# A change to a kernel

A Trainium2 kernel in raw Bass. Each change is traced through the code before it is run; then its result is given, and at the end why.

## The inputs

From the reference program:

~~~python
D_MODEL = 2048
BATCH = 1
SEQ = 512
DEPTH = 2
CHUNK = 64
N_MEM = 256
N_EVEN = (DEPTH + 1) // 2
N_ODD = DEPTH // 2
EPS = 1e-6
A_HEADS = 8
A_HEAD_DIM = 128
A_WIDTH = A_HEADS * A_HEAD_DIM
A_CONV = 4
B_HEADS = 8
B_QK_DIM = 64
B_QK_WIDTH = B_HEADS * 2 * B_QK_DIM
B_V_DIM = 2 * B_QK_DIM
B_WIDTH = B_HEADS * B_V_DIM
Q_BLOCK = 128
ROPE_THETA = 10000.0
C_WIDTH = D_MODEL
C_CONV = 3
M_HEADS = 4
M_HEAD_DIM = 128
M_WIDTH = M_HEADS * M_HEAD_DIM
AB_SIZES = (3 * A_WIDTH, A_WIDTH, A_HEADS, A_HEADS, B_QK_WIDTH, B_QK_WIDTH, B_WIDTH, B_WIDTH)
AB_IN = 4 * A_WIDTH + 2 * A_HEADS + 2 * B_QK_WIDTH + 2 * B_WIDTH
AB_OUT = A_WIDTH + B_WIDTH
kernel_name = 'hybrid_gdn_diffattn_shortconv_trunk'
_drawn_inputs = setup_inputs
def setup_inputs(seed: int = 0) -> dict:
    key = jax.random.key(seed)
    ks = jax.random.split(key, 22)
    f32 = jnp.float32
    def normal(k, shape, scale):
        return jax.random.normal(k, shape, f32) * scale
    def gain(k, shape):
        return 1.0 + normal(k, shape, 0.05)
    dt = jnp.exp(jax.random.uniform(ks[10], (N_EVEN, A_HEADS), f32, math.log(1e-3), math.log(1e-1)))
    return {
        'x': normal(ks[0], (BATCH, SEQ, D_MODEL), 1.0),
        'mem': normal(ks[1], (BATCH, N_MEM, D_MODEL), 1.0),
        'norm_pre': gain(ks[2], (DEPTH, D_MODEL)),
        'norm_post': gain(ks[3], (DEPTH, D_MODEL)),
        'xattn_norm_pre': gain(ks[4], (DEPTH, D_MODEL)),
        'xattn_norm_post': gain(ks[5], (DEPTH, D_MODEL)),
        'mem_norm': gain(ks[6], (DEPTH, D_MODEL)),
        'ab_w_in': normal(ks[7], (N_EVEN, D_MODEL, AB_IN), D_MODEL ** -0.5),
        'a_conv': normal(ks[8], (N_EVEN, A_CONV, 3 * A_WIDTH), A_CONV ** -0.5),
        'a_A_log': jnp.log(jax.random.uniform(ks[9], (N_EVEN, A_HEADS), f32, 1.0, 16.0)),
        'a_dt_bias': jnp.log(jnp.expm1(dt)),
        'a_out_norm': gain(ks[11], (N_EVEN, A_HEAD_DIM)),
        'b_lambda': normal(ks[12], (N_EVEN, 4, B_QK_DIM), 0.1),
        'b_out_norm': gain(ks[13], (N_EVEN, B_V_DIM)),
        'ab_w_out': normal(ks[14], (N_EVEN, AB_OUT, D_MODEL), AB_OUT ** -0.5),
        'c_w_in': normal(ks[15], (N_ODD, D_MODEL, 4 * C_WIDTH), D_MODEL ** -0.5),
        'c_conv': normal(ks[16], (N_ODD, C_CONV, C_WIDTH), C_CONV ** -0.5),
        'c_w_out': normal(ks[17], (N_ODD, C_WIDTH, D_MODEL), C_WIDTH ** -0.5),
        'm_w_q': normal(ks[18], (DEPTH, D_MODEL, 2 * M_WIDTH), D_MODEL ** -0.5),
        'm_w_kv': normal(ks[19], (DEPTH, D_MODEL, 2 * M_WIDTH), D_MODEL ** -0.5),
        'm_w_o': normal(ks[20], (DEPTH, M_WIDTH, D_MODEL), M_WIDTH ** -0.5),
    }
def setup_inputs(seed=0):
    import zlib
    import numpy as np
    out = dict(_drawn_inputs(seed))
    spreads = {}
    factors = {}
    for name, (base, spread) in spreads.items():
        noise = np.random.default_rng([zlib.crc32(name.encode()), seed]).standard_normal(out[name].shape)
        drawn = base * np.exp(spread * noise) if base else spread * noise
        out[name] = jnp.asarray(drawn.astype(out[name].dtype))
    for name, factor in factors.items():
        out[name] = (out[name] * factor).astype(out[name].dtype)
    return out
~~~

## The kernel

This version passes the check below. Parts that the changes do not touch are left out, as marked.

~~~python
import concourse.bass as bass
import concourse.mybir as mybir
import math
from contextlib import ExitStack
import numpy as np
F32, F32R = mybir.dt.float32, mybir.dt.float32r
ALU, ACT, AX = mybir.AluOpType, mybir.ActivationFunctionType, mybir.AxisListType
P = 128
T, D, MEM = 512, 2048, 256
KT = D // P
TT = T // P
EPS = 1e-6
HEADS, HD = 8, 128
QK = 64
MH = 4
# ... lines 16 to 24 left out
C_KV, P_KV = C_AB + 16 * AB_ITERS, P_AB + 4 * AB_ITERS
C_OUT0, P_OUT0 = C_KV + 32, P_KV + 8
C_Q0, P_Q0 = C_OUT0 + 32, P_OUT0 + 8
C_O0, P_O0 = C_Q0 + 16, P_Q0 + 4
C_C, P_C = C_O0 + 8, P_O0 + 8
C_OUT1, P_OUT1 = C_C + 128, P_C + 32
C_Q1, P_Q1 = C_OUT1 + 32, P_OUT1 + 8
# ... lines 32 to 43 left out
for _name, _width in (("norm_pre", 2 * KT), ("norm_post", 2 * KT), ("x_pre", 2 * KT), ("x_post", 2 * KT),
                      ("mem_norm", 2 * KT), ("a_conv", 24 * 4), ("c_conv", 16 * 3), ("a_norm", 1),
# ... lines 46 to 49 left out
class Steps:
    def __init__(self, sem, book):
        self.sem, self.book, self.n, self.i = sem, book, 0, 0
    def round(self, i):
        self.n, self.i = 0, i
    def did(self, name=None):
        self.n += 1
        if name is not None:
            self.book[name] = self.n
        self.book["/"] = max(self.book.get("/", 0), self.n)
        return self.sem, 1
    def __call__(self, name, i=0):
        return self.sem, i * self.book.get("/", 0) + self.book.get(name, 1)
    def last(self):
        return self.sem, self.i * self.book.get("/", 0) + self.n
def spread(n_hops, first, last):
    return [first + (k * (last - first)) // max(n_hops - 1, 1) for k in range(n_hops)]
D_HOPS = (["ss", "rows", "tr", "dk", "qb", "p0"] + [f"{x}{s}" for s in range(1, 6) for x in ("p", "y")]
          + ["uw"] + [f"{x}{c}" for c in range(T // CH) for x in ("r", "s")] + ["fs", "fb"])
B_HOPS = ["vt"]
for _h in "01":
    B_HOPS += ["a" + _h + "0"] + [f"{x}{_h}{t + (x == 'a')}" for t in range(TT) for x in ("a", "b")]
    B_HOPS += ["fs" + _h, "fb" + _h]
C_HOPS = [f"{x}{h}" for h in range(MH) for x in "sto"]
def weighted(names, first, last, weights):
    at_, total = [0.0], sum(weights.get(n, weights.get(n[0], 1.0)) for n in names[:-1])
    for n in names[:-1]:
        at_.append(at_[-1] + weights.get(n, weights.get(n[0], 1.0)))
# ... lines 78 to 84 stand in the diff
        split(c0 + AHEAD.index(k) + 1)
def hops_at(names, slots, lo, hi):
    return [n for n, s in zip(names, slots) if lo <= s < hi]
def build(nc, books, dram):
    ctx = ExitStack()
    with ctx:
        sb = lambda name, width, dt=F32: ctx.enter_context(nc.sbuf_tensor(name, [P, width], dt))
        sem = lambda name: ctx.enter_context(nc.semaphore(name))
        steps = lambda name: Steps(sem(name), books.setdefault(name, {}))
        X = sb("residual", KT * T)
        H_hi, H_lo = sb("input_hi", KT * T, F32R), sb("input_lo", KT * T, F32R)
# ... lines 96 to 101 left out
        gate_hi, gate_lo = sb("gate_hi", KT * 16, F32R), sb("gate_lo", KT * 16, F32R)
        work_w = 17000
        work = sb("work", work_w)
        acc = [ctx.enter_context(nc.psum_tensor(f"acc{n}", [P, T], F32)) for n in range(4)]
        m01 = ctx.enter_context(nc.psum_tensor("m01", [P, 2, T], F32))
        m23 = ctx.enter_context(nc.psum_tensor("m23", [P, 2, T], F32))
        start_banks = [acc[2][:, :], acc[3][:, :], m23[:, 0, :], m23[:, 1, :]]
# ... lines 109 to 125 left out
        def wk(n, start=None):
            start = wk.end if start is None else start
            wk.end = start + n
            assert wk.end <= work_w, wk.end
            return work[:, start:start + n]
        x_tok, sq_junk, norm_buf, gate_w = wk(TT * D, 0), wk(D), wk(2 * T), wk(KT * 16)
        lam_in = wk(4 * QK)
        qc, kc, vc, tanh_t = wk(2 * T, 0), wk(2 * T), wk(2 * T), wk(2 * T)
        side = wk.end
# ... lines 135 to 143 left out
        assert wk.end <= kv_at
# ... lines 145 to 147 left out
        Y, acc_sq, cq, cz = wk(KT * T, 0), wk(T), wk(MH * T), wk(MH * T)
        assert wk.end <= kv_at
# ... lines 150 to 159 left out
        xt = lambda k: X[:, bass.ds(k * T, T)]
        yt = lambda k: Y[:, bass.ds(k * T, T)]
        mem_g = lambda H, l, g: H[:, (l * 8 + g) * T:(l * 8 + g + 1) * T]
        mem_h = lambda H, l, k: H[:, l * KT * MEM + k * MEM:l * KT * MEM + (k + 1) * MEM]
# ... lines 164 to 168 left out
        hi_ready, lo_ready, chunk_used = sem("hi_ready"), sem("lo_ready"), sem("chunk_used")
        acc_free, z_tanh = sem("acc_free"), sem("z_tanh")
        const_set = sem("const_set")
        SM, SA, SV, SG = steps("start_mm"), steps("start_act"), steps("start_vec"), steps("start_pool")
        EA, EV = steps("evac_act"), steps("evac_vec")
        GM, GA, GV, GG = steps("delta_mm"), steps("delta_act"), steps("delta_vec"), steps("delta_pool")
        BM, BA, BV, BG = steps("attn_mm"), steps("attn_act"), steps("attn_vec"), steps("attn_pool")
        MM, MA, MV, MG = steps("mem_mm"), steps("mem_act"), steps("mem_vec"), steps("mem_pool")
        OA, OG = steps("outproj_act"), steps("outproj_pool")
        ZA, ZV = steps("split_act"), steps("split_vec")
# ... lines 179 to 185 stand in the diff
        def _(sp):
            sp.dma_start(const[:, :], dram["constants"][:, 0:RESIDENT_W]).then_inc(params_in, 16)
            sp.dma_start(par[:, :], dram["parameters"]).then_inc(params_in, 16)
            for t in range(TT):
                sp.dma_start(x_tok[:, t * D:(t + 1) * D], dram["x"][t * P:(t + 1) * P, :]).then_inc(x_in[t], 16)
            sp.dma_start(gate_w.rearrange("p (k n) -> p k n", n=16),
                         dram["ab_w_in"].rearrange("(k p) n -> p k n", p=P)[:, :, 4096:4096 + 16]).then_inc(gate_in, 16)
            sp.dma_start(lam_in, dram["lambda"]).then_inc(gate_in, 16)
            def load(w, col, g, kt0):
                if g >= RAW_SLOTS:
                    sp.wait_ge(lo_ready, g - RAW_SLOTS + 1)
                c = g % RAW_SLOTS
                src = w.rearrange("(k p) n -> p k n", p=P)[:, kt0:kt0 + 4, bass.ds(col, 256)]
                sp.dma_start(raw[:, c * CW:(c + 1) * CW].rearrange("p (k n) -> p k n", k=4), src)\
# ... lines 200 to 203 left out
            for it in range(AB_ITERS):
                i = it % 4
                for j, sec in enumerate((3072, 0, 1024, 2048)):
                    if it == 5 and j == 3:
                        sp.wait_ge(*GA("end", 3))
                        for m in range(2):
                            sp.dma_start(mem_tok[:, m * D:(m + 1) * D], dram["mem"][m * P:(m + 1) * P, :])\
                                .then_inc(mem_in[m], 16)
                    load_pair(dram["ab_w_in"], (AB_B if it >= 4 else 0) + sec + 256 * i, C_AB + 16 * it + 4 * j)
                    if it == 0 and j == 0:
                        for k in range(KT):
                            sp.wait_ge(*SA(f"copy{k}"))
                            sp.dma_start(dram["spill"][k], xt(k)).then_inc(spilled, 16)
# ... lines 217 to 219 left out
            for n in range(8):
                load_pair(dram["ab_w_out"], 256 * n, C_OUT0 + 4 * n)
                if n == 0:
                    for k in range(KT):
                        sp.wait_ge(*ZV(f"lo{k}"))
                        sp.dma_start(xt(k), dram["spill"][k]).then_inc(reloaded, 16)
# ... lines 226 to 230 left out
            cross_loads(0)
            for n in range(8):
                for j, sec in enumerate((0, 2, 1, 3)):
                    load_pair(dram["c_w_in"], sec * D + 256 * n, C_C + 16 * n + 4 * j)
            for n in range(8):
                load_pair(dram["c_w_out"], 256 * n, C_OUT1 + 4 * n)
# ... lines 237 to 243 stand in the diff
        @block.scalar
        def _(act):
            is_split = set()
            def split(g):
                if g >= CHUNKS or g in is_split:
                    return
                is_split.add(g)
                c, s = g % RAW_SLOTS, g % SPLIT_SLOTS
                act.wait_ge(raw_in[c], 16 * (g // RAW_SLOTS + 1))
                if g >= SPLIT_SLOTS:
                    act.wait_ge(chunk_used, g - SPLIT_SLOTS + 1)
                act.activation(w_hi[:, s * CW:(s + 1) * CW], raw[:, c * CW:(c + 1) * CW], ACT.Copy)\
                    .then_inc(hi_ready, 1)
# ... lines 257 to 263 left out
            split(0)
            act.wait_ge(gate_in, 32)
            act.activation(gate_hi[:, :], gate_w, ACT.Copy).then_inc(*SA.did("gate_hi"))
            def start_high(k):
                act.wait_ge(*SV(f"norm{k}"))
                act.activation(H_hi[:, k * T:(k + 1) * T], norm_buf[:, (k % 2) * T:(k % 2 + 1) * T], ACT.Copy)\
                    .then_inc(*SA.did(f"hi{k}"))
                split_ahead(split, k, C_AB)
            for k in range(KT):
                act.wait_ge(*SM(f"tr{k}"))
                act.activation(xt(k), start_banks[k % 4], ACT.Copy).then_inc(*SA.did(f"copy{k}"))
                if k:
                    start_high(k - 1)
            start_high(KT - 1)
# ... lines 278 to 291 left out
            def delta(name, i):
                if name == "begin":
                    GA.round(i)
# ... lines 295 to 311 left out
                elif name[0] == "p" and name != "p0":
                    act.wait_ge(*GM(name, i))
                    act.activation(prod, flat(m01), ACT.Copy).then_inc(*GA.did(name))
                elif name == "uw":
                    act.wait_ge(*GM("uw", i))
                    act.activation(u_tok, flat(m01), ACT.Copy).then_inc(*GA.did("u"))
                    act.activation(w_t, flat(m23), ACT.Copy).then_inc(*GA.did("w"))
                elif name == "s7":
                    act.wait_ge(*GM("s7", i))
                    act.activation(prod, flat(m23), ACT.Copy).then_inc(*GA.did())
                    act.activation(inv, flat(m23), ACT.Square).then_inc(*GA.did("o"))
                elif name == "end":
                    act.wait_ge(*GV("end", i))
                    act.activation(coef, minus_half[:, 0:1], ACT.Copy).then_inc(*GA.did("end"))
            def attn(name, i):
                if name in ("begin", "begin_k"):
                    src, tag = (kc, "rk") if name == "begin_k" else (qc, "rq")
                    if tag == "rk":
                        act.wait_ge(*BV("rq", i))
# ... lines 331 to 337 left out
                elif name == "vt":
                    act.wait_ge(*BM("vt", i))
                    act.activation(v_tok, flat(m01), ACT.Copy).then_inc(*BA.did("v"))
                elif name[0] == "a":
# ... lines 342 to 346 left out
                    if t < TT:
                        n = (t + 1) * P
                        act.wait_ge(*BV(f"nm{h}{t}", i))
# ... lines 350 to 353 left out
                elif name in ("b03", "b13"):
                    act.wait_ge(*BM(name, i))
                    act.activation(o_sb, M[3], ACT.Copy).then_inc(*BA.did())
                    act.activation(o_sq, M[3], ACT.Square).then_inc(*BA.did(f"o{name[1]}"))
            def tanh_z(it):
                pair = P_AB + 4 * it
                act.wait_ge(chunk_used, done_at(pair))
# ... lines 361 to 364 left out
                for n in range(2):
                    act.activation(tanh_t[:, n * T:(n + 1) * T], acc[2 * (pair % 2) + n][:, :], ACT.Tanh, scale=0.5)\
# ... lines 367 to 378 left out
            def mem_rows(m):
                act.wait_ge(*MG("pow"))
                o = slice(m * D, (m + 1) * D)
                act.activation(mem_tok[:, o], mem_tok[:, o], ACT.Copy, scale=t2[:, m:m + 1]).then_inc(*MA.did(f"n{m}"))
            def mem_high(l, g):
                if g == 0:
                    act.wait_ge(chunk_used, C_KV - 2 if l == 0 else C_KV)
                act.wait_ge(*MV(f"m{l}{g}"))
                act.activation(mem_g(H_hi, l, g), mem_scaled[g % 2][:, :], ACT.Copy).then_inc(*MA.did(f"hi{l}{g}"))
            for it in range(AB_ITERS):
                reply, i = (delta, it - 1) if it <= 4 else (attn, it - 5)
                for c in range(16):
                    split(C_AB + 16 * it + c + 1)
# ... lines 392 to 399 left out
                    if c == 2:
                        EA.round(it)
# ... lines 402 to 411 left out
                    if it:
# ... lines 413 to 416 left out
                        names, slots = (D_HOPS, D_SLOTS) if it <= 4 else (B_HOPS, B_SLOTS)
                        for k in range(4):
                            for name in hops_at(names, slots, 4 * c + k, 4 * c + k + 1):
                                reply(name, i)
                            if it == 7 and c >= 14:
                                mem_high(0, 4 * (c - 14) + k)
                        if c == 15 and it <= 4:
                            reply("end", i)
# ... lines 425 to 430 stand in the diff
                    if 1 <= c <= 2:
                        mem_high(1, 4 * (c - 1) + k)
                if c in (0, 3):
# ... lines 434 to 447 stand in the diff
                    if n:
                        act.wait_ge(*OG(f"a{2 * n + j - 2}", r))
                    act.activation(sqt[:, j * T:(j + 1) * T], yt(2 * n + j), ACT.Square)\
                        .then_inc(*OA.did(f"s{2 * n + j}"))
            def out_phase(r, c0, p0, per):
                OA.round(r)
                for n in range(8):
                    for c in range(per):
                        split(c0 + per * n + c + 1)
# ... lines 457 to 459 left out
            def norm(r):
                NA.round(r)
                split((C_Q0, C_C, C_Q1)[r] + 1)
                gain = ("x_pre", "norm_pre", "x_pre")[r]
                layer = (0, 1, 1)[r]
                for k in range(KT):
                    act.wait_ge(*NG(f"x{k}", r))
                    act.activation(H_hi[:, k * T:(k + 1) * T], xt(k), ACT.Copy, scale=pcol(gain, layer * KT + k))\
                        .then_inc(*NA.did(f"hi{k}"))
                    act.activation(yt(k), xt(k), ACT.Square).then_inc(*NA.did(f"sq{k}"))
                    split_ahead(split, k, (C_Q0, C_C, C_Q1)[r])
            def cross(l):
                CA.round(l)
# ... lines 473 to 476 left out
                def outputs(n):
                    act.wait_ge(chunk_used, LAYERS_Q[l] + 13)
                    for h in (2 * n, 2 * n + 1):
                        act.wait_ge(*CV(f"y{h}", l))
                        act.activation(H_hi[:, h * T:(h + 1) * T], cq[:, h * T:(h + 1) * T], ACT.Copy)\
                            .then_inc(*CA.did(f"hi{h}"))
                for c in range(16):
                    split(LAYERS_Q[l] + c + 1)
                    for name in hops_at(C_HOPS, C_SLOTS, 4 * c, 4 * c + 4):
# ... lines 486 to 492 left out
                        elif name[0] == "t":
                            act.wait_ge(*CM(name, l))
                            act.activation(cpt, flat(m23), ACT.Copy).then_inc(*CA.did(f"t{h}"))
                        else:
                            act.wait_ge(*CM(name, l))
                            act.activation(cq[:, h * T:(h + 1) * T], M[0], ACT.Copy, scale=0.5)\
                                .then_inc(*CA.did(f"o{h}"))
                    if c == 13:
                        gate(0)
                    if c == 15:
# ... lines 503 to 509 stand in the diff
            out_phase(1, C_O0, P_O0, 1)
            norm(1)
            def conv_tanh(n):
                pair = P_C + 4 * n + 3
                for j in range(2):
                    act.wait_ge(acc_free, 2 * pair + j + 1)
                    act.activation(uu[:, j * T:(j + 1) * T], bb[:, j * T:(j + 1) * T], ACT.Tanh, scale=0.5)\
                        .then_inc(*VA.did(f"z{j}"))
            for n in range(8):
                for c in range(16):
                    split(C_C + 16 * n + c + 1)
                    if n and c == 0:
# ... lines 522 to 533 stand in the diff
                for t in range(n):
                    last = pe.matmul(out(t), col(t).broadcast_to([P, P]), ident, start=True, stop=True)
                return last
            def chunk(g, pair, kt0, last_kt, width=T, hi=None, lo=None, ready=None, between=None):
                s = g % SPLIT_SLOTS
                hi = hi or (lambda k: H_hi[:, k * T:(k + 1) * T])
                lo = lo or (lambda k: H_lo[:, k * T:(k + 1) * T])
# ... lines 541 to 543 left out
                for k in range(4):
# ... lines 545 to 547 left out
                    for j in range(2):
                        o = s * CW + k * 256 + j * P
                        out = acc[2 * (pair % 2) + j][:, 0:width]
                        pe.matmul(out, w_hi[:, o:o + P], hi(kt), start=kt == 0, stop=False)
                        pe.matmul(out, w_hi[:, o:o + P], lo(kt), start=False, stop=False)
                        last = pe.matmul(out, w_lo[:, o:o + P], hi(kt), start=False, stop=kt == last_kt)
                    if k == 3:
                        last.then_inc(chunk_used, 1)
# ... lines 556 to 560 left out
            def start_transposes(k):
                if k >= 4:
                    pe.wait_ge(*SA(f"hi{k - 4}"))
# ... lines 564 to 574 left out
            def gates(step):
                if step == 0:
                    pe.wait_ge(*SV("gate_lo"))
                    pe.wait_ge(*SV("rs"))
                    for k in range(KT):
                        x, g = slice(k * T, (k + 1) * T), slice(k * 16, (k + 1) * 16)
                        pe.matmul(M[1][0:16, :], gate_hi[:, g], H_hi[:, x], start=k == 0, stop=False)
                        pe.matmul(M[1][0:16, :], gate_hi[:, g], H_lo[:, x], start=False, stop=False)
                        last = pe.matmul(M[1][0:16, :], gate_lo[:, g], H_hi[:, x], start=False, stop=k == KT - 1)
# ... lines 584 to 595 left out
            def delta(name, i):
# ... lines 597 to 632 left out
                elif name == "p0":
                    pe.wait_ge(*GG("c0", i))
# ... lines 635 to 687 left out
            def attn(name, i):
                if name == "vt":
                    BM.round(i)
                    if i == 0:
                        pe.wait_ge(*GA("end", 3))
                    else:
                        pe.wait_ge(*BV("y1", i - 1))
# ... lines 695 to 697 left out
                elif name[0] == "a":
                    h, t = int(name[1]), int(name[2])
                    if t:
                        pe.wait_ge(*BV(f"att{h}{t - 1}", i))
                        for j in range(t):
                            last = pe.transpose(M[2][:, j * P:(j + 1) * P], att[:, j * P:(j + 1) * P], ident)
                    elif h == 0:
                        pe.wait_ge(*BA("v", i))
                        pe.wait_ge(*BV("rk", i))
                    else:
                        pe.wait_ge(*BV("y0", i))
# ... lines 709 to 767 left out
            for c in range(32):
# ... lines 769 to 779 left out
                chunk(C_KV + c, P_KV + c // 4, 4 * (c % 4), KT - 1, width=MEM, between=between,
                      ready=(lambda kt: MV(f"lo{l}{kt // 2}")) if c % 16 < 4 else None,
                      hi=lambda k: mem_h(H_hi, l, k), lo=lambda k: mem_h(H_lo, l, k))
# ... lines 783 to 787 left out
            def norm(r):
# ... lines 789 to 795 left out
                pe.wait_ge(*NG("pow", r))
                rows(lambda t: M[1][:, t * P:(t + 1) * P], lambda t: powed[:, t:t + 1], TT).then_inc(*NM.did("rows"))
            def next_rms(r, c, k):
# ... lines 799 to 803 left out
                if (c, k) == (7, 1):
                    pe.wait_ge(*NG("pow2", r))
                    rows(lambda t: M[1][:, t * P:(t + 1) * P], lambda t: powed[:, t:t + 1], TT)\
                        .then_inc(*NM.did("rows2"))
            def cross(l, r):
                CM.round(l)
# ... lines 810 to 829 left out
                for c in range(16):
                    def between(k):
                        next_rms(r, c, k)
                        for name in hops_at(C_HOPS, C_SLOTS, 4 * c + k, 4 * c + k + 1):
                            hop(name)
                    chunk(LAYERS_Q[l] + c, P_Q[l] + c // 4, 4 * (c % 4), KT - 1, between=between,
                          ready=(lambda kt: NV(f"lo{kt}", r)) if c < 4 else None)
                out_phase(LAYERS_O[l], P_O[l], 1, lambda kt: CV(f"lo{kt}", l))
            out_phase(C_OUT0, P_OUT0, 4, lambda kt: ZV(f"lo{kt}", 0))
# ... lines 839 to 841 left out
            for n in range(8):
                for c in range(16):
                    chunk(C_C + 16 * n + c, P_C + 4 * n + c // 4, 4 * (c % 4), KT - 1,
                          between=(lambda k: next_rms(1, c, k)) if n == 0 else None,
                          ready=(lambda kt: NV(f"lo{kt}", 1)) if n == 0 and c < 4 else None)
            out_phase(C_OUT1, P_OUT1, 4, lambda kt: ZV(f"lo{kt}", 1))
            norm(2)
            cross(1, 2)
# ... lines 850 to 858 stand in the diff
                    last = pe.transpose(acc[n % 4][:, j * P:(j + 1) * P],
                                        X[:, (4 * kg + j) * T + t * P:(4 * kg + j) * T + (t + 1) * P], ident)
                last.then_inc(*FM.did(f"o{n}"))
        @block.vector
        def _(dve):
            TTO, STT, TS = dve.tensor_tensor, dve.scalar_tensor_tensor, dve.tensor_scalar
            is_split = set()
            def split(g):
                if g >= CHUNKS or g in is_split:
                    return
                is_split.add(g)
                c, s = g % RAW_SLOTS, g % SPLIT_SLOTS
                dve.wait_ge(hi_ready, g + 1)
                TTO(w_lo[:, s * CW:(s + 1) * CW], raw[:, c * CW:(c + 1) * CW],
                    w_hi[:, s * CW:(s + 1) * CW].bitcast(F32), ALU.subtract).then_inc(lo_ready, 1)
            def bank(pair, n, width=T):
                return acc[2 * (pair % 2) + n][:, 0:width]
# ... lines 876 to 878 left out
            TTO(norm_buf[:, 0:2 * QK].rearrange("p (a n) -> p a n", a=2), lam4[:, :, 0, :], lam4[:, :, 1, :], ALU.mult)\
# ... lines 880 to 884 left out
            TS(stat[:, 0:4], stat[:, 0:4], 1.0 / D, EPS, ALU.mult, ALU.add).then_inc(*SV.did("stat"))
            split(0)
            dve.wait_ge(*SA("gate_hi"))
            TTO(gate_lo[:, :], gate_w, gate_hi[:, :].bitcast(F32), ALU.subtract).then_inc(*SV.did("gate_lo"))
            dve.wait_ge(*SM("rows"))
            dve.tensor_copy(rs[:, :], M[1]).then_inc(*SV.did("rs"))
            def start_low(k):
                dve.wait_ge(*SA(f"hi{k}"))
                TTO(H_lo[:, k * T:(k + 1) * T], norm_buf[:, (k % 2) * T:(k % 2 + 1) * T],
                    H_hi[:, k * T:(k + 1) * T].bitcast(F32), ALU.subtract).then_inc(*SV.did(f"lo{k}"))
            for k in range(KT):
# ... lines 896 to 899 left out
                if k:
                    start_low(k - 1)
                    split_ahead(split, k - 1, C_AB)
            start_low(KT - 1)
# ... lines 904 to 906 left out
            def gates_in():
# ... lines 908 to 911 left out
                TTO(v(t2), g16[:, HEADS:2 * HEADS, :], over_row(p_("dt_bias"), HEADS, TT), ALU.add)\
# ... lines 913 to 938 left out
            def decays():
# ... lines 940 to 942 left out
                TTO(k_in_scale, k_in_scale, beta, ALU.mult).then_inc(*SV.did("kin"))
            def delta(name, i):
# ... lines 945 to 948 left out
                if name == "ss":
                    GV.round(i)
                    dve.wait_ge(*GM("ss", i))
                    TS(stat, M[0][:, 0:16], 0.25, EPS, ALU.mult, ALU.add).then_inc(*GV.did("stat"))
# ... lines 953 to 955 left out
                elif name == "rows":
                    dve.wait_ge(*GM("rows", i))
                    TTO(kc, kc, flat(m01), ALU.mult).then_inc(*GV.did())
                    TTO(qc, qc, flat(m23), ALU.mult).then_inc(*GV.did("qn"))
# ... lines 960 to 963 left out
                elif name == "dk":
# ... lines 965 to 968 left out
                    TTO(q_dec, qc, prod, ALU.mult).then_inc(*GV.did("qd"))
                    dve.wait_ge(*GA("gam", i))
                    then(TTO(n_t, flat(m23), gam, ALU.mult), "nt0")
                elif name == "qb":
                    dve.wait_ge(*GM("qb", i))
                    TTO(n_t, flat(m23), n_t, ALU.mult).then_inc(*GV.did("nt"))
                    TTO(qk_t, flat(m01), gam, ALU.mult).then_inc(*GV.did("qk"))
                elif name == "p0":
                    dve.wait_ge(*GM("p0", i))
                    TTO(tiles(inv), over_tiles(ident, 8), psum_tiles(m01), ALU.subtract).then_inc(*GV.did())
                    TTO(tiles(inv_t), over_tiles(ident, 8), tiles(c_t), ALU.subtract).then_inc(*GV.did("y0"))
                elif name[0] == "y":
                    dve.wait_ge(*GM(name, i))
                    if name != "y5":
                        dve.wait_ge(*GV.last())
                        TTO(inv, inv, flat(m23), ALU.subtract).then_inc(*GV.did())
                    TTO(inv_t, inv_t, flat(m01), ALU.subtract).then_inc(*GV.did(name))
                elif name == "uw":
                    dve.memset(state, 0.0).then_inc(*GV.did("st0"))
                elif name[0] == "r":
# ... lines 989 to 992 left out
                    TTO(head2(v_new[ps, :]), head2(u_tok[ps, :])[:, :, t * P:(t + 1) * P],
                        head2(M[0][ps, 0:2 * HD]), ALU.subtract).then_inc(*GV.did(f"vn{c}"))
                elif name[0] == "s" and name != "s7":
# ... lines 996 to 998 left out
                    for h in range(2):
                        o = slice(h * HD, (h + 1) * HD)
                        STT(out=state[:, o], in0=state[:, o], scalar=chunk_decay[:, bass.ds(half * 32 + (2 * i + h) * TT + t, 1)],
                            in1=M[1][:, o], op0=ALU.mult, op1=ALU.add).then_inc(*GV.did(f"st{c + 1}"))
                elif name == "fs":
                    dve.wait_ge(*GM("fs", i))
                    TS(stat[:, 0:8], M[0][:, 0:8], 1.0 / HD, EPS, ALU.mult, ALU.add).then_inc(*GV.did("fstat"))
                elif name == "fb":
# ... lines 1007 to 1009 left out
                    TTO(y, y, prod, ALU.mult).then_inc(*GV.did("end"))
            def attn(name, i):
                def then(ins, tag=None):
                    ins.then_inc(*BV.did(tag))
                    dve.wait_ge(*BV.last())
                if name in ("begin", "begin_k"):
# ... lines 1016 to 1023 left out
                    TTO(dst, dst, rot, ALU.add).then_inc(*BV.did("r" + tag))
                elif name[0] == "a" and name[2] != "4":
# ... lines 1026 to 1030 left out
                    TS(nmx[:, 0:2], mx[:, 0:2], -QK ** -0.5, None, ALU.mult).then_inc(*BV.did(f"nm{h}{t}"))
                    dve.wait_ge(*BA(f"p{h}{t}", i))
                    then(dve.reciprocal(rsum[:, 0:2], ssum[:, 0:2]))
                    TTO(coef, rsum[:, 1:2], neg_lam, ALU.mult).then_inc(*BV.did())
                    then(TS(att[:, 0:n], prob[:, 0:n], rsum[:, 0:1], None, ALU.mult))
                    STT(out=att[:, 0:n], in0=prob[:, T:T + n], scalar=coef, in1=att[:, 0:n], op0=ALU.mult,
                        op1=ALU.add).then_inc(*BV.did(f"att{h}{t}"))
                elif name[:2] == "fs":
                    dve.wait_ge(*BM(name, i))
                    TS(stat[:, 0:4], M[0][:, 0:4], 1.0 / HD, EPS, ALU.mult, ALU.add).then_inc(*BV.did("stat" + name[2]))
                elif name[:2] == "fb":
# ... lines 1042 to 1045 left out
                    TTO(y, y, o_sb, ALU.mult).then_inc(*BV.did(f"y{h}"))
            def convolve(it, sec, n):
                pair = P_AB + 4 * it + 1 + sec
                src, dst = bank(pair, n), (qc, kc, vc)[sec][:, n * T:(n + 1) * T]
                tap = lambda k: pcol("a_conv", (8 * sec + 2 * it + n) * 4 + k)
                dve.wait_ge(chunk_used, done_at(pair))
                TS(dst, src, tap(3), None, ALU.mult).then_inc(*EV.did())
# ... lines 1053 to 1065 left out
            def keep(it, sec, n):
                pair = P_AB + 4 * it + 1 + sec
                dve.wait_ge(chunk_used, done_at(pair))
                dve.tensor_copy((qc, kc, vc)[sec][:, n * T:(n + 1) * T], bank(pair, n)).then_inc(acc_free, 1)
            def gate_z(it):
                pair = P_AB + 4 * it
                if it == 0:
                    dve.wait_ge(spilled, 16 * KT)
# ... lines 1074 to 1086 left out
            def mem_stat():
                dve.wait_ge(*MA("ss"))
                TTO(t1[:, 4:6], t1[:, 0:2], t1[:, 2:4], ALU.add).then_inc(*MV.did())
                dve.wait_ge(*MV.last())
                TS(t1[:, 6:8], t1[:, 4:6], 1.0 / D, EPS, ALU.mult, ALU.add).then_inc(*MV.did("stat"))
            def mem_low(l, g):
                def low(g):
                    dve.wait_ge(*MA(f"hi{l}{g}"))
                    TTO(mem_g(H_lo, l, g), mem_scaled[g % 2][:, :], mem_g(H_hi, l, g).bitcast(F32), ALU.subtract)\
                        .then_inc(*MV.did(f"lo{l}{g}"))
                dve.wait_ge(*MM(f"t{l}{g}"))
                dve.wait_ge(*MV.last())
                gain = p_("mem_norm")[:, l * KT + 2 * g:l * KT + 2 * g + 2]
                rows_of = lambda t: t.rearrange("p (k n) -> p k n", n=MEM)
                TTO(rows_of(mem_scaled[g % 2][:, :]), rows_of(acc[2 * l + g % 2][:, :]), over_row(gain, 2, MEM), ALU.mult)\
# ... lines 1102 to 1106 left out
            for it in range(AB_ITERS):
                reply, i = (delta, it - 1) if it <= 4 else (attn, it - 5)
                for c in range(16):
                    split(C_AB + 16 * it + c + 1)
# ... lines 1111 to 1114 left out
                    if c == 2:
                        EV.round(it)
# ... lines 1117 to 1128 left out
                    if it:
# ... lines 1130 to 1133 left out
                        names, slots = (D_HOPS, D_SLOTS) if it <= 4 else (B_HOPS, B_SLOTS)
# ... lines 1135 to 1139 left out
            def take_kv(q, c):
                l, j, pair = q // 4, q % 4, P_KV + q
                if c == 0:
                    dve.wait_ge(chunk_used, done_at(pair))
# ... lines 1144 to 1147 left out
                            dve.tensor_copy(v_feat[:, n * MEM:(n + 1) * MEM], bank(pair, n, MEM))\
                                .then_inc(*MV.did(f"vf{l}{j}"))
                elif c == 2 and j >= 2:
                    dve.wait_ge(*MM(f"v{l}{j}"))
                    for n in range(2):
                        h = 2 * (j - 2) + n
# ... lines 1154 to 1159 stand in the diff
                    for n in range(2):
                        keep(7, 2, n)
                if 1 <= c <= 2:
                    for k in range(4):
                        mem_low(1, 4 * (c - 1) + k)
                if c in (0, 3):
                    attn("begin_k" if c else "begin", 3)
                if c >= 4:
# ... lines 1168 to 1182 stand in the diff
                    for j in range(2):
                        dve.tensor_copy(yt(2 * n + j), bank(p0 + n, j)).then_inc(acc_free, 1)
                for n in range(8):
                    for c in range(per):
                        split(c0 + per * n + c + 1)
                        if c == 0 and n:
                            take(n - 1)
                take(7)
            def norm(r):
                NV.round(r)
                dve.wait_ge(*NM("ss", r))
                TS(stat[:, 0:4], M[0][:, 0:4], 1.0 / D, EPS, ALU.mult, ALU.add).then_inc(*NV.did("stat"))
                if r < 3:
                    split((C_Q0, C_C, C_Q1)[r] + 1)
# ... lines 1197 to 1200 left out
                def low(k):
                    dve.wait_ge(*NA(f"hi{k}", r))
                    STT(out=H_lo[:, k * T:(k + 1) * T], in0=xt(k), scalar=pcol(pre, next_layer * KT + k),
                        in1=H_hi[:, k * T:(k + 1) * T].bitcast(F32), op0=ALU.mult, op1=ALU.subtract)\
                        .then_inc(*NV.did(f"lo{k}"))
                for k in range(KT):
                    if k == 0:
# ... lines 1208 to 1213 stand in the diff
                            split_ahead(split, k, (C_Q0, C_C, C_Q1)[r])
                if pre:
                    low(KT - 2)
                    low(KT - 1)
                    dve.wait_ge(*NA("sq15", r))
            def sum_squares(r, c):
                for t in {3: (0, 1), 4: (2,), 5: (3,)}.get(c, ()):
                    o = slice(t * P, (t + 1) * P)
                    dve.reduce_sum(acc_sq[:, o], Y[:, :].rearrange("p (k t) -> p t k", k=KT)[:, o, :], axis=AX.X)\
                        .then_inc(*NV.did("sum"))
                if c == 6:
                    dve.wait_ge(*NM("ss2", r))
                    TS(stat[:, 0:4], M[0][:, 0:4], 1.0 / D, EPS, ALU.mult, ALU.add).then_inc(*NV.did("stat2"))
# ... lines 1227 to 1230 left out
            def cross(l, r):
                CV.round(l)
# ... lines 1233 to 1235 left out
                def take(n):
                    dve.wait_ge(chunk_used, done_at(P_Q[l] + n))
                    for j in range(2):
                        dst = (cq, cz)[n // 2][:, (2 * (n % 2) + j) * T:(2 * (n % 2) + j + 1) * T]
                        TTO(dst, bank(P_Q[l] + n, j), rs[:, :], ALU.mult).then_inc(acc_free, 1)
                def gate(n):
                    for h in (2 * n, 2 * n + 1):
                        o = slice(h * T, (h + 1) * T)
                        dve.wait_ge(*CA(f"zt{h}", l))
                        STT(out=cz[:, o], in0=zt(h), scalar=1.0, in1=cz[:, o], op0=ALU.add, op1=ALU.mult)\
                            .then_inc(*CV.did(f"zz{h}"))
                def outputs(n):
                    for h in (2 * n, 2 * n + 1):
# ... lines 1249 to 1252 left out
                        TTO(cq[:, o], cq[:, o], cz[:, o], ALU.mult).then_inc(*CV.did(f"y{h}"))
                    for h in (2 * n, 2 * n + 1):
                        o = slice(h * T, (h + 1) * T)
                        dve.wait_ge(*CA(f"hi{h}", l))
                        TTO(H_lo[:, o], cq[:, o], H_hi[:, o].bitcast(F32), ALU.subtract).then_inc(*CV.did(f"lo{h}"))
                def reply(name):
                    h = int(name[1])
                    s4 = flat(m01).rearrange("p (t m) -> p t m", m=MEM)
                    if name[0] == "s":
# ... lines 1262 to 1267 left out
                        TTO(c4, c4, over_row(rsum, TT, MEM), ALU.mult).then_inc(*CV.did(f"p{h}"))
                for c in range(16):
                    split(LAYERS_Q[l] + c + 1)
# ... lines 1271 to 1273 left out
                    for name in hops_at(C_HOPS, C_SLOTS, 4 * c, 4 * c + 4):
# ... lines 1275 to 1283 left out
            def take_conv(n, j):
                pair = P_C + 4 * n + j
                dve.wait_ge(chunk_used, done_at(pair))
                for k in range(2):
                    o = slice(k * T, (k + 1) * T)
                    dst = (uu, cu, bb, bb)[j]
                    if j == 3:
                        dve.wait_ge(*VV.last())
                    TTO(dst[:, o], bank(pair, k), rs[:, :], ALU.mult).then_inc(acc_free, 1)
                dve.wait_ge(acc_free, 2 * (pair + 1))
                for k in range(2):
                    o = slice(k * T, (k + 1) * T)
                    tap = lambda d: pcol("c_conv", (2 * n + k) * 3 + d)
                    if j == 1:
                        TTO(cu[:, o], cu[:, o], uu[:, o], ALU.mult).then_inc(*VV.did())
                        dve.wait_ge(*VV.last())
                        TS(cv[:, o], cu[:, o], tap(2), None, ALU.mult).then_inc(*VV.did())
                        for d in (1, 2):
                            dve.wait_ge(*VV.last())
                            STT(out=cv[:, k * T + d:(k + 1) * T], in0=cu[:, k * T:(k + 1) * T - d], scalar=tap(2 - d),
                                in1=cv[:, k * T + d:(k + 1) * T], op0=ALU.mult, op1=ALU.add).then_inc(*VV.did())
                    elif j == 2:
                        if k == 0:
                            dve.wait_ge(*VV.last())
                        TTO(cv[:, o], cv[:, o], bb[:, o], ALU.mult).then_inc(*VV.did())
                    elif j == 3:
                        dve.wait_ge(*VA(f"z{k}", n))
                        STT(out=bb[:, o], in0=uu[:, o], scalar=1.0, in1=bb[:, o], op0=ALU.add, op1=ALU.mult)\
                            .then_inc(*VV.did())
# ... lines 1313 to 1319 stand in the diff
            norm(1)
            for n in range(8):
                for c in range(16):
                    split(C_C + 16 * n + c + 1)
                    if n == 0:
                        sum_squares(1, c)
                    if n and c == 0:
                        take_conv(n - 1, 3)
                    if c == 1:
                        VV.round(n)
                    if c == (7 if n == 0 else 4):
# ... lines 1331 to 1346 stand in the diff
                return pool.tensor_tensor(dst[:, 0:n], src[:, 0:n], minus_half[:, 0:n], ALU.pow)
            pool.memset(minus_half, -0.5).then_inc(const_set, 1)
            pool.wait_ge(const_set, 1)
            pool.wait_ge(*SV("stat"))
            power(stat, powed, 4).then_inc(*SG.did("pow"))
            for i in range(4):
                GG.round(i)
# ... lines 1354 to 1368 left out
            def attention_pair(i):
                BG.round(i)
# ... lines 1371 to 1375 left out
                for src, dst, tag in ((qc, qr, "q"), (kc, kr, "k")):
                    pool.tensor_tensor(head2(dst), head2(src), cos, ALU.mult).then_inc(*BG.did("cos_" + tag))
                for h in range(2):
                    if h:
                        pool.wait_ge(*BM("fb0", i))
                    pool.wait_ge(*BV(f"stat{h}", i))
# ... lines 1382 to 1388 left out
            for r in range(4):
                OG.round(r)
                NG.round(r)
                if r == 0:
                    pool.wait_ge(reloaded, 16 * KT)
                else:
                    pool.wait_ge(*NM("ss2", r - 1))
                pool.memset(acc_sq, 0.0).then_inc(*OG.did())
                for k in range(KT - 2):
                    pool.wait_ge(*OA(f"s{k}", r))
                    pool.wait_ge(*OG.last())
                    pool.tensor_tensor(acc_sq, acc_sq, sqt[:, (k % 2) * T:(k % 2 + 1) * T], ALU.add)\
                        .then_inc(*OG.did(f"a{k}"))
# ... lines 1402 to 1409 stand in the diff
def done_at(pair):
    for p0, c0, n, per in ((P_O1, C_O1, 8, 1), (P_Q1, C_Q1, 4, 4), (P_OUT1, C_OUT1, 8, 4), (P_C, C_C, 32, 4),
                           (P_O0, C_O0, 8, 1), (P_AB, C_AB, 52, 4)):
        if not isinstance(pair, int) or pair >= p0:
            return c0 + per * (pair - p0 + 1)
def shape_constants():
# ... lines 1416 to 1433 left out
def kernel(x, mem, norm_pre, norm_post, xattn_norm_pre, xattn_norm_post, mem_norm, ab_w_in, a_conv, a_A_log,
# ... lines 1435 to 1437 left out
    gains = lambda g: np.asarray(g).reshape(2 * KT, P).T
# ... lines 1439 to 1449 left out
    for final in (False, True):
        nc = bacc.Bacc("TRN2", target_bir_lowering=False, num_devices=1)
        dram = {n: nc.dram_tensor("in_" + n, a.shape, F32, kind="ExternalInput").ap() for n, a in arrays.items()}
        dram["spill"] = nc.dram_tensor("spill", (KT, P, T), F32, kind="Internal").ap()
# ... lines 1454 to 1457 left out
~~~

## The check

Each version is built for the chip and then run in the instruction-level simulator with its race detector on. The run must end, and the outputs must be finite and agree with the reference within bounds. A version can fail by a data race, a semaphore race, a deadlock, NaN or inf, wrong values, a read of memory that it has not written, or a refusal by the build. The simulator fills memory that was never written with NaN and refuses most reads of bytes that still belong to an earlier tile.

## Change 1, to the kernel above

~~~diff
--- before.py
+++ after.py
@@ -78,7 +78,8 @@
     return [first + int(a * (last - first) / total) for a in at_]
 D_REPLY = {"ss": 4.5, "rows": 3.0, "tr": 6.0, "dk": 6.0, "qb": 3.5, "p0": 3.0, "p": 1.7, "y": 3.0, "uw": 3.0,
            "r": 1.5, "s": 1.9, "s7": 3.0, "fs": 4.5}
-D_SLOTS, B_SLOTS, C_SLOTS = weighted(D_HOPS, 10, 63, D_REPLY), spread(len(B_HOPS), 16, 62), spread(len(C_HOPS), 34, 62)
+D_SLOTS, B_SLOTS, C_SLOTS = weighted(D_HOPS, 12, 63, D_REPLY), spread(len(B_HOPS), 18, 63), spread(len(C_HOPS), 34, 62)
+VECTOR_ADDS = (1, 4, 7, 10, 13)
 AHEAD = (0, 8, 12, 15)
 def split_ahead(split, k, c0):
     if k in AHEAD:
@@ -179,7 +180,7 @@
         NM, NA, NV, NG = steps("norm_mm"), steps("norm_act"), steps("norm_vec"), steps("norm_pool")
         CM, CA, CV = steps("cross_mm"), steps("cross_act"), steps("cross_vec")
         VA, VV = steps("conv_act"), steps("conv_vec")
-        FM, FV = steps("final_mm"), steps("final_vec")
+        FM, FA, FV, FG = (steps("final_" + n) for n in ("mm", "act", "vec", "pool"))
         block = ctx.enter_context(nc.Block())
         LAYERS_Q, LAYERS_O, P_Q, P_O = (C_Q0, C_Q1), (C_O0, C_O1), (P_Q0, P_Q1), (P_O0, P_O1)
         @block.sync
@@ -237,7 +238,7 @@
             cross_loads(1)
             for n in range(16):
                 kg, t = n // TT, n % TT
-                sp.wait_ge(*FV(f"o{n}"))
+                sp.wait_ge(*FA(f"o{n}"))
                 sp.dma_start(dram["out"][t * P:(t + 1) * P, kg * T:(kg + 1) * T], yt(n)).then_inc(out_done, 16)
             sp.wait_ge(out_done, 16 * 16)
             sp.wait_ge(spilled, 16 * KT)
@@ -425,6 +426,19 @@
                         if c == 15 and it == 4:
                             act.wait_ge(*GA.last())
                             act.dma_start(rope_tab, dram["constants"][:, RESIDENT_W:]).then_inc(tables_in, 16)
+            def split_input(r, src, c0, first=0, end=KT):
+                if first == 0:
+                    ZA.round(r)
+                if end == KT:
+                    split(c0 + 1)
+                for k in range(first, end):
+                    if k % 2 == 0:
+                        if r == 1:
+                            act.wait_ge(*VV("y1", k // 2))
+                        elif k == KT - 2:
+                            act.wait_ge(*BV("y1", 3))
+                    act.wait_ge(chunk_used, c0 - 16 if r == 0 and k < 8 else c0 if r == 0 else c0 - 3 + k // 4)
+                    act.activation(H_hi[:, k * T:(k + 1) * T], src(k), ACT.Copy).then_inc(*ZA.did(f"hi{k}"))
             for c in range(32):
                 split(C_KV + c + 1)
                 for k in range(4):
@@ -434,14 +448,8 @@
                     attn("begin_k" if c else "begin", 3)
                 for name in hops_at(B_HOPS, B_SLOTS, 2 * c, 2 * c + 2):
                     attn(name, 3)
-            def split_input(r, src, c0):
-                ZA.round(r)
-                act.wait_ge(chunk_used, c0)
-                for k in range(KT):
-                    if k == 0:
-                        act.wait_ge(*((BV("y1", 3)) if r == 0 else VV("y1", 7)))
-                    act.activation(H_hi[:, k * T:(k + 1) * T], src(k), ACT.Copy).then_inc(*ZA.did(f"hi{k}"))
-                    split_ahead(split, k, c0)
+                if c >= 24:
+                    split_input(0, xt, C_OUT0, c - 24, c - 23)
             def out_square(r, n, pair):
                 for j in range(2):
                     act.wait_ge(acc_free, 2 * pair + j + 1)
@@ -503,7 +511,7 @@
                         outputs(0)
                 gate(1)
                 outputs(1)
-            split_input(0, xt, C_OUT0)
+            split_input(0, xt, C_OUT0, 8)
             out_phase(0, C_OUT0, P_OUT0, 4)
             norm(0)
             cross(0)
@@ -522,12 +530,17 @@
                         conv_tanh(n - 1)
                     if c == 1:
                         VA.round(n)
+                    if n == 7 and c >= 13:
+                        split_input(1, yt, C_OUT1, 4 * (c - 13), 4 * (c - 12))
             conv_tanh(7)
-            split_input(1, yt, C_OUT1)
+            split_input(1, yt, C_OUT1, 12)
             out_phase(2, C_OUT1, P_OUT1, 4)
             norm(2)
             cross(1)
             out_phase(3, C_O1, P_O1, 1)
+            for n in range(16):
+                act.wait_ge(*FM(f"o{n}"))
+                act.activation(yt(n), acc[n % 4][:, :], ACT.Copy).then_inc(*FA.did(f"o{n}"))
         @block.tensor
         def _(pe):
             def rows(out, col, n, at_=None):
@@ -850,9 +863,10 @@
             norm(3)
             for n in range(16):
                 kg, t = n // TT, n % TT
-                pe.wait_ge(*NG(f"x{4 * kg + 3}", 3))
+                pe.wait_ge(*FG(f"x{max(k for k in range(4 * kg + 4) if k not in VECTOR_ADDS)}"))
+                pe.wait_ge(*FV(f"x{max(k for k in range(4 * kg + 4) if k in VECTOR_ADDS)}"))
                 if n >= 4:
-                    pe.wait_ge(*FV(f"o{n - 4}"))
+                    pe.wait_ge(*FA(f"o{n - 4}"))
                 else:
                     pe.wait_ge(acc_free, 2 * (P_O1 + 8))
                 for j in range(4):
@@ -1154,6 +1168,15 @@
                         dst = mv[:, l * 2 * MH * HD:(l + 1) * 2 * MH * HD].rearrange("p (m h n) -> p m h n", m=2, h=MH)
                         dve.tensor_copy(dst[:, :, h, :], bank(pair, 0)[:, n * MEM:(n + 1) * MEM].rearrange(
                             "p (m n) -> p m n", m=2)).then_inc(acc_free, 1)
+            def split_input(r, src, c0, first=0, end=KT):
+                if first == 0:
+                    ZV.round(r)
+                if end == KT:
+                    split(c0 + 1)
+                for k in range(first, end):
+                    dve.wait_ge(*ZA(f"hi{k}", r))
+                    TTO(H_lo[:, k * T:(k + 1) * T], src(k), H_hi[:, k * T:(k + 1) * T].bitcast(F32), ALU.subtract)\
+                        .then_inc(*ZV.did(f"lo{k}"))
             for c in range(32):
                 split(C_KV + c + 1)
                 if c == 0:
@@ -1168,15 +1191,10 @@
                     take_kv(c // 4 - 1, c % 4)
                 for name in hops_at(B_HOPS, B_SLOTS, 2 * c, 2 * c + 2):
                     attn(name, 3)
+                if c >= 24:
+                    split_input(0, xt, C_OUT0, c - 24, c - 23)
             take_kv(7, 0)
             take_kv(7, 2)
-            def split_input(r, src, c0):
-                ZV.round(r)
-                for k in range(KT):
-                    dve.wait_ge(*ZA(f"hi{k}", r))
-                    TTO(H_lo[:, k * T:(k + 1) * T], src(k), H_hi[:, k * T:(k + 1) * T].bitcast(F32), ALU.subtract)\
-                        .then_inc(*ZV.did(f"lo{k}"))
-                    split_ahead(split, k, c0)
             def out_phase(c0, p0, per):
                 def take(n):
                     dve.wait_ge(chunk_used, done_at(p0 + n))
@@ -1208,6 +1226,9 @@
                         dve.wait_ge(acc_free, 2 * (P_OUT0 + 8, P_O0 + 8, P_OUT1 + 8, P_O1 + 8)[r])
                     STT(out=yt(k), in0=yt(k), scalar=pcol(post, layer * KT + k), in1=M[1], op0=ALU.mult, op1=ALU.mult)\
                         .then_inc(*(NV if r < 3 else FV).did(f"y{k}"))
+                    if r == 3 and k in VECTOR_ADDS:
+                        dve.wait_ge(*FV.last())
+                        TTO(xt(k), xt(k), yt(k), ALU.add).then_inc(*FV.did(f"x{k}"))
                     if k >= 2 and pre:
                         low(k - 2)
                         if k > 2:
@@ -1313,7 +1334,7 @@
                         dve.wait_ge(*VV.last())
                         STT(out=yt(2 * n + k), in0=cv[:, o], scalar=0.5, in1=bb[:, o], op0=ALU.mult, op1=ALU.mult)\
                             .then_inc(*VV.did(f"y{k}"))
-            split_input(0, xt, C_OUT0)
+            split_input(0, xt, C_OUT0, 8)
             out_phase(C_OUT0, P_OUT0, 4)
             norm(0)
             cross(0, 0)
@@ -1331,16 +1352,14 @@
                         take_conv(n, 0)
                     if c in (8, 12):
                         take_conv(n, c // 4 - 1)
+                    if n == 7 and c >= 13:
+                        split_input(1, yt, C_OUT1, 4 * (c - 13), 4 * (c - 12))
             take_conv(7, 3)
-            split_input(1, yt, C_OUT1)
+            split_input(1, yt, C_OUT1, 12)
             out_phase(C_OUT1, P_OUT1, 4)
             norm(2)
             cross(1, 2)
             norm(3)
-            for n in range(16):
-                dve.wait_ge(*FM(f"o{n}"))
-                dve.wait_ge(*NG(f"x{4 * (n // 4) + 3}", 3))
-                dve.tensor_copy(yt(n), acc[n % 4][:, :]).then_inc(*FV.did(f"o{n}"))
         @block.gpsimd
         def _(pool):
             def power(src, dst, n):
@@ -1402,8 +1421,10 @@
                 pool.wait_ge(*NV("stat", r))
                 power(stat, powed, 4).then_inc(*NG.did("pow"))
                 for k in range(KT):
+                    if r == 3 and k in VECTOR_ADDS:
+                        continue
                     pool.wait_ge(*(NV(f"y{k}", r) if r < 3 else FV(f"y{k}")))
-                    pool.tensor_tensor(xt(k), xt(k), yt(k), ALU.add).then_inc(*NG.did(f"x{k}"))
+                    pool.tensor_tensor(xt(k), xt(k), yt(k), ALU.add).then_inc(*(NG if r < 3 else FG).did(f"x{k}"))
                 if r < 3:
                     pool.wait_ge(*NV("stat2", r))
                     power(stat, powed, 4).then_inc(*NG.did("pow2"))
~~~

### Trace

1. Hunks in order.
- Slots: `D_SLOTS` starts at 12 instead of 10, `B_SLOTS` runs 18..63 instead of 16..62; new tuple `VECTOR_ADDS`.
- Semaphores: `FA` and `FG` join `FM` and `FV`.
- SP: output DMAs of `yt(n)` wait on `FA`.
- ACT: `split_input` takes a range. For r=0, k=0..7 run in the KV loop at c=24..31 and k=8..15 after it. For r=1, k=0..11 run at n=7, c=13..15 and k=12..15 after. It touches `H_hi`, `X`, `Y`, `ZA`, `chunk_used`, `BV`, `VV`.
- ACT: new final copies `acc[n % 4]` to `yt(n)`.
- PE: final transposes wait on `FG` and `FV`, and on `FA` for bank reuse.
- DVE: `split_input` has the same ranges (`H_lo`, `ZV`); five adds into `xt(k)` in `norm(3)`; final copies removed.
- Pool: skips those five adds, and the others of r=3 count on `FG`.

2. Hop slots. `B_HOPS` has 1 + 2*(1+8+2) = 23 names, so slot k is 18 + (45k)//22: 18, 20, ..., 60, then 63. ACT and DVE in the KV loop take `2 * c, 2 * c + 2`, so slot 63 falls in c=31 and nothing is dropped. No two hops share a c there. In the main loop the range 4c+k reaches 63, as `D_SLOTS` already did. PE's KV hop lines are left out; how they cover slot 63 is not visible.

3. `D_SLOTS` shift. With 8 chunks of 64 the weights before the last hop sum to about 85.3, so dk goes to about slot 20 and qb to about 23. Can a convolution overwrite `qc` before delta has used it? The q pair of an iteration is chunks 4..7, so its convolve cannot start before chunk 7 is done. PE's qb hop belongs to chunk 5 and DVE's qb reply waits `GM("qb", i)`. The shift of at most two slots stays well ahead of c=8. The convolve placement lines are left out.

4. r=0, destination. Memory chunks of l=0 (C_KV..C_KV+15) read `H_hi` and `H_lo` columns 0..4095, which is k=0..7; l=1 reads 8..15. ACT waits `c0 - 16` = C_KV+16 for k<8, and C_KV+32 for k>=8. Each chunk increments on its last matmul, and the Trainium skill's TensorE page says MATMULs start and complete in program order, so the count means the reads are finished. DVE writes `H_lo` only after `ZA(f"hi{k}", r)`, hence after the same wait. `mem_high(1, ...)` at c=1,2 writes only k=8..15. Closed.

5. r=0, source. The old code waited `BV("y1", 3)` before k=0; the new one only at k=14. Who orders the earlier reads? ACT's `delta("end", i)` waits `GV("end", i)` for i=0..3 at c=15 of it=1..4, covering delta outputs. For attention rounds 0..2, ACT's `begin_k` at KV c=3 waits `BV("rq", 3)`; that count is past `y1` of round 2, because DVE alone increments `BV` in queue order. That leaves round 3, covered by `elif k == KT - 2`. This assumes outputs sit at tiles 2i and 8+2i. The definition of `y` is left out, but `ab_w_out` contracts A rows then B rows in that order, which fits. The wait at 14 then protects 14 and 15.

6. Reload of `X`. SP waits `ZV(f"lo{k}")` and overwrites `xt(k)`. Tiles 0..6 may now be reloaded while attention round 3 still runs. That round writes its own pair, 14 and 15, whose `lo` follows `y1`. ACT's read precedes `ZA`, DVE's read precedes `ZV`, so no reader of `xt(k)` remains. Pool still waits `reloaded` at 16*KT.

7. r=0, deadlock. At c=24 ACT needs chunk_used C_KV+16. PE reaches that with banks freed by `take_kv(2, ...)` at DVE c=12 and splits long issued, so it does not depend on c>=24. After the loop ACT runs `split(c0 + 1)`, which needs chunk_used c0+2-SPLIT_SLOTS. The old `split_ahead` did the same split after only hi0 existed, when chunk c0 could not yet finish, so SPLIT_SLOTS is at least 2 and the need is at most c0. SP loads all four c0 chunks before its first `ZV` wait; c0+4 is requested only in `out_phase`, after lo15 can be produced. No cycle.

8. Counters. `ZA.round(r)` and `ZV.round(r)` run only when `first == 0`; later calls continue n to 16. Round 1 begins at n=7, c=13. So lo15 is 16 in round 0 and 32 in round 1, matching `i * "/" + name`.

9. r=1, source. ACT waits `VV("y1", k // 2)` at even k. `take_conv(n, 3)` writes `yt(2n)`, `yt(2n+1)` and counts y1 last, before `VV.round(n + 1)` at c=1. At c=13..15, k=0..11 needs n=0..5, issued by then. k=12 needs n=6 (issued at n=7, c=0); k=14 needs n=7, issued by `take_conv(7, 3)` before DVE's last call, while ACT has already issued `conv_tanh(7)`. Closed.

10. r=1, destination and progress. C_OUT1 = C_C+128. Chunk n=7, c=12 is C_OUT1-4 and last reads k=0..3; ACT waits `c0 - 3 + k // 4` = C_OUT1-3. k=4..7 wait -2, k=8..11 wait -1, k=12..15 wait 0. Exact. Chunk 12 was split at c=11 and its bank pair was freed by `take_conv(7, 1)` at c=8; chunks 13 and 14 are split at c=12 and 13. At c=15 `split(C_OUT1)` needs at most C_OUT1-1 with two slots. ACT and DVE are never both waiting on something behind them.

11. Final adds. DVE writes `yt(k)`, waits `FV.last()`, then adds into `xt(k)`: the same-engine read-after-write has the semaphore the Trainium skill's VectorE page demands. Both operands are full-partition SBUF tiles. Pool skips exactly k=1, 4, 7, 10, 13, so no tile is added twice or missed. ACT's earlier reads of `xt(k)` from `norm(2)` ended at `NA("sq15", r)`.

12. PE waits. kg=0: `FG x3`, `FV x1`; kg=1: x6, x7; kg=2: x11, x10; kg=3: x15, x13. Each pair covers k<=4kg+3. Remaining uses of `NG x` printed are r<3, while `NG` in round 3 only counts pow.

13. ACT final copy. Does it overwrite `yt(n)` while an add still reads it? n is within 4kg..4kg+3, and `FM(f"o{n}")` follows the waits of step 12, so that add is done. Bank reuse: PE waits `FA o{n-4}`; the first four wait all of `acc_free`. DVE may still be reading `M[1]`, which is `m01`, a different bank from `acc`. SP's DMA waits `FA`, which ACT increments on completion. ACT reading PSUM is legal.

14. Weighing. The riskiest new access is ACT reading `xt(0..13)` in split_input(0) without the old `y1` wait; `BV("rq", 3)` and `GV("end", 3)` close it. The early `H_hi` overwrites match chunk counts exactly. The residual doubt is PE's unseen KV hop lines at slot 63 and the hidden convolve placement. No fault follows from the printed lines, so a pass is expected.

Verdict before the run: it passes the check (chance of passing: 86 in 100).

### Result

The version passed the check.

## Why change 1 passed

A near version failed with a data race:

~~~text
RaceCondition: Single-core race (core 0)
READ(residual) without proper synchronization with prior op WRITE(residual) which is Pool instruction #75, but this READ is only synchronized with Pool instructions through #74.
Prior Instruction I-19292 :  PL TensorTensor wait:S[norm_vec]>=4 out=[dt.float32@residual_set+1024:[[8192, 128], [1, 512]]] in=[dt.float32@residual_set+1024:[[8192, 128], [1, 512]], dt.float32@work_set+1024:[[17000, 128], [1, 512]]] op=AluOpType.add  update:S[norm_pool]++1
[cut]
~~~

From that version to this one:

~~~diff
--- before.py
+++ after.py
@@ -181,5 +181,5 @@
         CM, CA, CV = steps("cross_mm"), steps("cross_act"), steps("cross_vec")
         VA, VV = steps("conv_act"), steps("conv_vec")
-        FM, FA, FV = steps("final_mm"), steps("final_act"), steps("final_vec")
+        FM, FA, FV, FG = (steps("final_" + n) for n in ("mm", "act", "vec", "pool"))
         block = ctx.enter_context(nc.Block())
         LAYERS_Q, LAYERS_O, P_Q, P_O = (C_Q0, C_Q1), (C_O0, C_O1), (P_Q0, P_Q1), (P_O0, P_O1)
@@ -864,5 +864,5 @@
             for n in range(16):
                 kg, t = n // TT, n % TT
-                pe.wait_ge(*NG(f"x{max(k for k in range(4 * kg + 4) if k not in VECTOR_ADDS)}", 3))
+                pe.wait_ge(*FG(f"x{max(k for k in range(4 * kg + 4) if k not in VECTOR_ADDS)}"))
                 pe.wait_ge(*FV(f"x{max(k for k in range(4 * kg + 4) if k in VECTOR_ADDS)}"))
                 if n >= 4:
@@ -1425,5 +1425,5 @@
                         continue
                     pool.wait_ge(*(NV(f"y{k}", r) if r < 3 else FV(f"y{k}")))
-                    pool.tensor_tensor(xt(k), xt(k), yt(k), ALU.add).then_inc(*NG.did(f"x{k}"))
+                    pool.tensor_tensor(xt(k), xt(k), yt(k), ALU.add).then_inc(*(NG if r < 3 else FG).did(f"x{k}"))
                 if r < 3:
                     pool.wait_ge(*NV("stat2", r))
~~~

The easiest place to break is the step count kept by `Steps`, not the five adds themselves. `did` stores one position per name, `self.book[name] = self.n`, and `__call__` uses that position in every round. The last round to run therefore overwrites it. This rule comes from the code.

In rounds 0 to 2 `norm_pool` counts pow 1, x0 2, x1 3, x2 4. The near version skipped x1 in round 3 but still counted on `NG`, so the book held x2 = 3. A round 0 wait for x2 was then met by the add of x1. The message agrees. The Pool add at `residual_set+1024` is tile 2 (1024 / 512), it waits `S[norm_vec]>=4`, it is Pool instruction #75, and the reader was ordered only through #74. The reader is cut; it is likely ACT after `act.wait_ge(*NG(f"x{k}", r))`.

`(NG if r < 3 else FG).did(f"x{k}")` prevents this. `norm_pool` counts only pow in round 3, still at position 1, and rounds 0 to 2 keep the full sequence. `FG` has a single round: x0 1, x2 2, x3 3, up to x15 11. PE waits on those counts together with `FV`.

On a chip. No chip run of this version is shown, and a pass in the simulator leaves that open.

The trace in hindsight. Step 12 decided it: its four pairs of waits recount correctly, and it notes that round 3 of `NG` "only counts pow". It does not say why that matters: a shortened round would rewrite positions that rounds 0 to 2 use. Step 8 used the same formula for `ZV` only.

Step 7 has a false detail: "banks freed by `take_kv(2, ...)` at DVE c=12". Count C_KV+16 needs pair P_KV+3, which reuses the banks of pair P_KV+1, taken by `take_kv(1, ...)` from c=8. The conclusion stands.

Steps 2 and 3 left PE's KV hop lines and the convolve placement open, and step 5 assumed where `y` lies. The pass settles these for the simulator.

To carry over. When a change drops counted steps from one round of a semaphore whose name-to-count book is shared by all rounds, recount the positions that the other rounds will wait for, or check that the shortened round counts elsewhere.
